# A change to a kernel

A Trainium2 kernel in raw Bass. Each change is traced through the code before it is run; then its result is given, and at the end why.

## The inputs

From the reference program:

~~~python
D_MODEL = 1024
BATCH = 1
SEQ = 128
DEPTH = 1
DEC_BATCH = 1
DEC_SEQ = 512
PAST_LEN = 128
GRID_W = 64
EPS = 1e-6
FOURIER_GROUPS = 8
FOURIER_GROUP_DIM = 128
FOURIER_DIM = FOURIER_GROUPS * FOURIER_GROUP_DIM
D_INNER = 2 * D_MODEL
HEAD_DIM = 64
N_HEADS = D_INNER // HEAD_DIM
N_GROUPS = 4
HEADS_PER_GROUP = N_HEADS // N_GROUPS
D_STATE = 128
GN = N_GROUPS * D_STATE
CONV_DIM = D_INNER + 2 * GN
CONV_W = 5
CHUNK = 128
COL_Z = FOURIER_DIM
COL_XBC = COL_Z + D_INNER
COL_DT = COL_XBC + CONV_DIM
COL_GATE = COL_DT + 2 * N_HEADS
D_IN_PROJ = COL_GATE + 2 * D_MODEL
PEER_HEADS = 8
N_KEYS = 128
N_EXPERTS = N_KEYS * N_KEYS
D_KEY = 256
HALF_KEY = D_KEY // 2
TOPK = 16
TOKEN_BLOCK = 128
kernel_name = 'hybrid_fnet_ssd_peer_diffusion_step'
_drawn_inputs = setup_inputs
def setup_inputs(seed: int = 0) -> dict:
    key = jax.random.key(seed)
    ks = jax.random.split(key, 32)
    f32 = jnp.float32
    nrm = lambda k, shape, s: jax.random.normal(k, shape, f32) * s
    dt0 = jnp.exp(jax.random.uniform(ks[14], (DEPTH, 2, N_HEADS), f32, np.log(1e-3), np.log(1e-1)))
    return {
        'x_prompt': nrm(ks[0], (BATCH, SEQ, D_MODEL), 1.0),
        'x_sample': nrm(ks[1], (DEC_BATCH, DEC_SEQ, D_MODEL), 1.0),
        'state_ssd': nrm(ks[2], (DEC_BATCH, DEPTH, 2, N_HEADS, HEAD_DIM, D_STATE), 0.1),
        'c': nrm(ks[3], (DEC_BATCH, D_MODEL), 1.0),
        'c_ctx': nrm(ks[4], (D_MODEL,), 1.0),
        'w_ada': nrm(ks[5], (DEPTH, D_MODEL, 6 * D_MODEL), 0.3 * D_MODEL ** -0.5),
        'b_ada': nrm(ks[6], (DEPTH, 6 * D_MODEL), 0.02),
        'norm_mix_pre': 1.0 + nrm(ks[7], (DEPTH, D_MODEL), 0.02),
        'norm_mix_post': 1.0 + nrm(ks[8], (DEPTH, D_MODEL), 0.02),
        'norm_ffn_pre': 1.0 + nrm(ks[9], (DEPTH, D_MODEL), 0.02),
        'norm_ffn_post': 1.0 + nrm(ks[10], (DEPTH, D_MODEL), 0.02),
        'w_in': nrm(ks[11], (DEPTH, D_MODEL, D_IN_PROJ), D_MODEL ** -0.5),
        'w_conv': nrm(ks[12], (DEPTH, CONV_W, CONV_DIM), CONV_W ** -0.5),
        'b_conv': nrm(ks[13], (DEPTH, CONV_DIM), 0.02),
        'a_log': jnp.log(jax.random.uniform(ks[15], (DEPTH, 2, N_HEADS), f32, 1.0, 16.0)),
        'dt_bias': dt0 + jnp.log(-jnp.expm1(-dt0)),
        'd_skip': 1.0 + nrm(ks[16], (DEPTH, 2, N_HEADS), 0.1),
        'ssd_norm': 1.0 + nrm(ks[17], (DEPTH, D_INNER), 0.02),
        'w_fourier': nrm(ks[18], (DEPTH, FOURIER_DIM, D_MODEL), FOURIER_DIM ** -0.5),
        'w_ssd_out': nrm(ks[19], (DEPTH, D_INNER, D_MODEL), D_INNER ** -0.5),
        'w_out': nrm(ks[20], (DEPTH, D_MODEL, D_MODEL), D_MODEL ** -0.5),
        'peer_query': nrm(ks[21], (DEPTH, D_MODEL, PEER_HEADS * D_KEY), D_MODEL ** -0.5),
        'peer_sub_keys': nrm(ks[22], (DEPTH, PEER_HEADS, 2, N_KEYS, HALF_KEY), HALF_KEY ** -0.5),
        'peer_u': nrm(ks[23], (DEPTH, N_EXPERTS, D_MODEL), D_MODEL ** -0.5),
        'peer_v': nrm(ks[24], (DEPTH, N_EXPERTS, D_MODEL), D_MODEL ** -0.5),
    }
def setup_inputs(seed=0):
    import zlib
    import numpy as np
    out = dict(_drawn_inputs(seed))
    spreads = {}
    factors = {'state_ssd': 3.555,
     'norm_mix_post': 4.766,
     'norm_ffn_post': 8.0,
     'd_skip': 2.868,
     'ssd_norm': 4.597}
    for name, (base, spread) in spreads.items():
        noise = np.random.default_rng([zlib.crc32(name.encode()), seed]).standard_normal(out[name].shape)
        drawn = base * np.exp(spread * noise) if base else spread * noise
        out[name] = __import__('jax').numpy.asarray(drawn.astype(out[name].dtype))
    for name, factor in factors.items():
        out[name] = (out[name] * factor).astype(out[name].dtype)
    return out
~~~

## The kernel

This version passes the check below. Parts that the changes do not touch are left out, as marked.

~~~python
from contextlib import ExitStack, contextmanager
import numpy as np
import concourse.bass as bass
from concourse import mybir
from concourse.bass import ds
F32 = mybir.dt.float32
BF16 = mybir.dt.bfloat16
U32 = mybir.dt.uint32
I32 = mybir.dt.int32
ACT = mybir.ActivationFunctionType
ALU = mybir.AluOpType
AX = mybir.AxisListType
P = 128
D = 1024
KT = D // P
# ... lines 16 to 23 left out
COL_Z, COL_X = 1024, 3072
# ... lines 25 to 28 left out
PH, TOPK, NKEY = 8, 16, 128
# ... lines 30 to 35 left out
JOB_ADA, JOB_XBC, JOB_U, JOB_TAIL = 0, 12, 20, 22
CTX, LAT4 = (0,), (1, 2, 3, 4)
STAGES = ("GB0", "SO0", "SO1", "GB1", "SO2", "SO3", "WO0", "WO1")
TAIL = ([("c", n) for n in ("Z0", "Z1", "Z2", "Z3", "FO0", "FO1", "GA0", "GA1") + STAGES]
# ... lines 40 to 43 left out
JOB = {job: JOB_TAIL + i for i, job in enumerate(TAIL)}
def product_numbers():
    q, first = 10, {}
    for who, name in TAIL:
# ... lines 48 to 51 left out
Q = product_numbers()
def q_end(who, name):
    return Q[who, name] + len(TILES[who])
def gate_numbers():
    n, first = 0, {}
    for who, name in TAIL:
        if name[:2] in ("Z0", "Z1", "Z2", "Z3", "GA", "SO"):
            first[who, name] = n
            n += len(TILES[who])
    return first
G = gate_numbers()
def g_end(who, name):
    return G[who, name] + len(TILES[who])
# ... lines 65 to 77 stand in the diff
CSTEPS = PH * TOPK + LEAD
WITH = {"FO1": (1, 1, 1, 1), "GA0": (1, 1, 1, 1), "GA1": (1, 1, 1, 1), "Z0": (2, 2, 2, 2), "Z1": (2, 2, 2, 2),
        "Z2": (2, 2, 2, 2), "Z3": (2, 2, 2, 2), "GB0": (3, 3, 3, 3), "SO0": (2, 2, 2, 2), "SO1": (2, 2, 2, 2),
        "GB1": (3, 3, 3, 3), "SO2": (2, 2, 2, 2), "SO3": (2, 2, 2, 2), "WO0": (2, 2, 2, 2), "WO1": (2, 2, 2, 2)}
TOPS_AT = {2: 2, 8: 3, 14: 4, 20: 5, 26: 6, 32: 7}
def gates_before():
    at, done, s = {}, 0, 0
    for name, counts in WITH.items():
        for i, n in enumerate(counts):
            at[name, i] = []
            while done >= TOPK * (s + 1):
                at[name, i].append(s)
                s += 1
            done += n
    return at, s, done
GATES, GATES_DONE, STEPS_DONE = gates_before()
PICKS = PH * TOPK
APART, WHOLE = (1, 2), (3, 4)
GATHERED = 3 * PICKS
U_SLOT = [k % 4 for k in range(PICKS + 32)] + [2 + k % 4 for k in range(PICKS + 32, GATHERED)]
V_SLOT = [k % 4 for k in range(GATHERED)]
def turns(slots):
    seen, number, before = {}, [], []
    for k, slot in enumerate(slots):
        before.append(seen.get(slot, (0, None))[1])
        seen[slot] = (seen.get(slot, (0, None))[0] + 1, k)
        number.append(seen[slot][0])
# ... lines 105 to 107 left out
APART_LEAD = 40
ASTEPS = 2 * PICKS + APART_LEAD
CTX_BESIDE = (5, 5, 5, 5, 4, 4, 0, 0)
APART_BESIDE = (0, 0, 0, 0, 0, 4, 8, 8)
APART_TOP_BESIDE = {3: 0, 5: 1, 7: 2}
APART_TOP_AT = {16 * n - 9: n for n in range(3, 2 * PH)}
APART_EARLY = 20
# ... lines 115 to 122 stand in the diff
NSLOT = 6
BLOCKS = ([("u", i) for i in FIRST_ORDER]
          + [blk for i in SECOND_ORDER for blk in (("v", i), ("u", HALF + i))]
          + [("v", HALF + i) for i in SECOND_ORDER])
B_SLOT = ([n % NSLOT for n in range(HALF)] + [n % NSLOT for n in range(2 * HALF)] + [n % NSLOT for n in range(HALF)])
B_TURN, B_BEFORE = turns(B_SLOT)
B_NUMBER = {blk: n for n, blk in enumerate(BLOCKS)}
U_ORDER = FIRST_ORDER + [HALF + i for i in SECOND_ORDER]
S_NUMBER = {i: n for n, i in enumerate(U_ORDER)}
# ... lines 132 to 134 left out
START_BETWEEN = START_1 + sum(APART_BUILD)
START_2 = START_BETWEEN + APART_BETWEEN
START_LAST = START_2 + sum(APART_BUILD)
def gates_of_apart():
    at = {}
    for n in range(2 * PH):
# ... lines 141 to 143 left out
        elif step < START_BETWEEN:
            where = ("build", 0, (step - START_1) * UNITS // sum(APART_BUILD))
        elif step < START_2:
            where = ("between", (step - START_BETWEEN) * HALF // APART_BETWEEN)
        elif step < START_LAST:
            where = ("build", 1, (step - START_2) * UNITS // sum(APART_BUILD))
        else:
            where = ("last",)
        at.setdefault(where, []).append(PH + n)
    return at
APART_GATES = gates_of_apart()
NORM_STEP = PICKS + APART_LEAD + 2
NORM_AT = (NORM_STEP - START_BETWEEN) * HALF // APART_BETWEEN
NORM_TOPS = PH + min(n for j, n in APART_TOP_AT.items() if j > PICKS + APART_LEAD)
RESULT_1_AT = NORM_STEP + 8
BESIDE = {2: 3, 5: 4, 8: 5}
THIRDS = (0, 3, 6, KT)
COPY_AT = {u + 1: i for u, i in BESIDE.items()}
CONV_AT = {2: 2, 4: 3, 7: 4}
SILU_AT = {1: 0, 2: 1, 3: 2, 5: 3, 8: 4}
FOURIER_BESIDE = {0: 3, 1: 4, 2: 5, 3: 6, 4: 7, 6: 8, 8: 9}
TURN = (4, 3, 2, 1, 0)
# ... lines 166 to 184 left out
        start, before = self.n, self.marks
# ... lines 186 to 190 left out
def layer_kernel(nc, a, outs):
    y_out, st_out = outs
    with ExitStack() as ctx:
# ... lines 194 to 197 left out
        bank = [ctx.enter_context(nc.psum_tensor(f"bank{i}", [P, 512], F32)) for i in range(8)]
# ... lines 199 to 217 left out
        KB = 256
# ... lines 219 to 227 left out
        ring = [at(20 + 16 * s, 16 * KB) for s in range(2)]
# ... lines 229 to 271 left out
        h2Tp = [at(kb, KT * 2 * P).rearrange("p (k t) -> p k t", k=KT) for kb in (52, 150)]
        keys_l = at(60, 16 * P).rearrange("p (i n) -> p i n", i=16)
        qTl = [at(100 + i, 2 * P) for i in range(8)]
# ... lines 275 to 283 left out
        def m_lhs(t):
            return (lambda k: mTc[:, k, :]) if t == 0 else (lambda k: mTl[:, k, (t - 1) * P:t * P])
# ... lines 286 to 289 left out
        def mix(t):
            return mix_c if t == 0 else mix_l[:, t - 1, :]
# ... lines 292 to 299 left out
        pv_c, pv_a = at(135.25, D), [at(16, D), at(178, D)]
# ... lines 301 to 314 left out
        scratch = at(118, 6 * KB)
        sw, sw2 = (at(118 + i, 256).rearrange("p (h n) -> p h n", h=2) for i in range(2))
# ... lines 317 to 331 left out
        def s(name):
            if name not in S:
                S[name] = sem(name)
            return S[name]
# ... lines 336 to 358 left out
        def _(sp):
# ... lines 360 to 366 left out
            def load(n, src, cols, first=False, k=KT, off=0):
# ... lines 368 to 371 left out
                sp.dma_start(dst, src).then_inc(w_in[n % 2 if isinstance(n, int) else load.slot], 16)
# ... lines 373 to 391 left out
            def group_states(g, next_weights):
                next_weights()
                wait_alone(sp, s("y_full"), g * 10 + 1)
                wait_alone(sp, s("tr_free"), g * XB_UNITS + T_XB)
# ... lines 396 to 408 left out
            def slot_free(n):
                if n - 2 < JOB_TAIL:
                    sp.wait_ge(s("w_free"), n - 1)
                    return
                who, name = TAIL[n - 2 - JOB_TAIL]
                if name[0] == "Q" and who == "c":
# ... lines 415 to 420 stand in the diff
                n, j = JOB[who, name], int(name[-1])
                slot_free(n)
                wide = slice(512 * j, 512 * j + 512)
                src = {"Z": lambda: win[:, :, COL_Z + 512 * j:COL_Z + 512 * j + 512],
                       "FO": lambda: wf[:, :, wide],
                       "GA": lambda: win[:, :, COL_GATE + 512 * j:COL_GATE + 512 * j + 512],
                       "GB": lambda: win[:, :, COL_GATE + D + 512 * j:COL_GATE + D + 512 * j + 512],
                       "SO": lambda: wso[:, :, 256 * j:256 * j + 256],
                       "WO": lambda: wo[:, :, wide],
                       "Q": lambda: wq[:, :, wide]}[name[:-1]]()
                k, cols = (16, 256) if name[:2] == "SO" else (KT, 512)
                sp.dma_start(ring[n % 2].rearrange("p (k c) -> p k c", k=k)[:, :, 0:cols], src).then_inc(w_in[n % 2], 16)
# ... lines 433 to 450 left out
            sp.wait_ge(s("tm_full"), q_end("l", "GB1"))
# ... lines 452 to 454 left out
            sp.wait_ge(s("tr_full"), T_ML + 8)
# ... lines 456 to 458 left out
            sp.wait_ge(s("tm_full"), q_end("l", "WO1"))
            sp.dma_start(keys_l, a["keys"]).then_inc(s("keys_l_in"), 16)
# ... lines 461 to 473 left out
            def load_block(n):
                kind, i = BLOCKS[n]
                block_free(n)
                if HALF <= n < HALF + NSLOT and B_SLOT[n] >= 4:
                    sp.wait_ge(s("g_full"), UNITS)
                if 3 * HALF <= n < 3 * HALF + NSLOT and B_SLOT[n] >= 4:
                    sp.wait_ge(s("g_full"), 2 * UNITS)
                src = a["peer_ut"][i] if kind == "u" else a["peer_v"][NKEY * i:NKEY * i + NKEY, :]
                sp.dma_start(blocks[B_SLOT[n]], src).then_inc(b_in[B_SLOT[n]], 16)
# ... lines 483 to 487 left out
        def _(pe):
            for nm in ("y_full",):
                pe.nop().then_inc(s(nm), 1)
            mm = nc.tensor.matmul
            def need(n):
                pe.wait_ge(w_in[n % 2], loaded(n))
# ... lines 494 to 513 left out
            def transpose_unit(u, blocks, bk=None):
                if not isinstance(u, int) or u >= 2:
                    pe.wait_ge(s("tr_free"), u - 1)
                b = bank[5 + (u % 2 if bk is None else bk)]
                for i, blk in enumerate(blocks):
                    last = nc.tensor.transpose(b[:, i * P:(i + 1) * P], blk, ident)
                last.then_inc(s("tr_full"), 1)
# ... lines 521 to 547 left out
            pe.wait_ge(s("tr_free"), T_XB)
# ... lines 549 to 560 left out
            mm(bank[0][:, 0:320], ones, dA.rearrange("p t h -> p (t h)"), start=True, stop=True).then_inc(s("cs_full"), 1)
            pe.wait_ge(s("identb_ready"), 1)
            def fourier_tile(q):
# ... lines 564 to 568 left out
                if q >= 2:
                    pe.wait_ge(s("tm_free"), q - 1)
# ... lines 571 to 574 left out
                last.then_inc(s("tm_full"), 1)
                if t == NT - 1:
                    pe.wait_ge(s("tm_full"), q + 1)
                    pe.nop().then_inc(s("w_free"), 1)
            def scan_group(g, overlap):
                def beside(i):
                    xbc_tile(g + 1, i) if overlap else fourier_tile(i)
# ... lines 582 to 595 left out
                pe.wait_ge(s("tr_free"), g * XB_UNITS + T_XB + 7)
                for k, (d, c) in enumerate(STATES):
# ... lines 598 to 602 left out
                    mm(bank[k % 2][:, :], Btok[:, c, :], xd[:, k, :], start=True, stop=True).then_inc(s("st_full"), 1)
# ... lines 604 to 656 left out
            def job(who, name, lhs, k_tiles=KT, cols=512):
                need(JOB[who, name])
                w = ring[JOB[who, name] % 2].rearrange("p (k c) -> p k c", k=k_tiles)
                for i, t in enumerate(TILES[who]):
                    q, rows_of = Q[who, name] + i, lhs(t)
                    pe.wait_ge(s("tm_free"), q - 4)
                    for k in range(k_tiles):
                        last = mm(bank[q % 5][:, 0:cols], rows_of(k), w[:, k, :], start=(k == 0), stop=(k == k_tiles - 1))
                    last.then_inc(s("tm_full"), 1)
# ... lines 666 to 679 left out
            pe.wait_ge(s("tm_free"), 10)
            for j in range(4):
                job("c", f"Z{j}", h_lhs)
            pe.wait_ge(s("tm_free"), q_end("c", "Z3"))
            pe.wait_ge(s("posm_in"), 32)
            pe.wait_ge(s("chm_in"), 16)
            def over_positions(f):
# ... lines 687 to 690 left out
                half = Us[f // 4]
# ... lines 692 to 724 left out
            pe.wait_ge(s("tr_free"), T_YC + 4)
# ... lines 726 to 735 left out
            pe.wait_ge(s("tr_free"), T_MC + 2)
# ... lines 737 to 739 left out
            pe.wait_ge(s("h2_ready"), 1)
            for h in range(2):
                transpose_unit(T_HC + h, [h2c[:, (4 * h + i) * P:(4 * h + i + 1) * P] for i in range(4)])
            pe.wait_ge(s("tr_free"), T_HC + 2)
            pe.wait_ge(s("tm_free"), q_end("l", "FO0"))
# ... lines 745 to 778 left out
            job("l", "GB0", h_lhs)
            turn_y(3)
            pe.wait_ge(s("tr_free"), T_YL + 16)
            job("l", "SO0", y_lhs, 16, 256)
            job("l", "SO1", y_lhs, 16, 256)
            job("l", "GB1", h_lhs)
            job("l", "SO2", y_lhs, 16, 256)
            job("l", "SO3", y_lhs, 16, 256)
            row_units(8, (0, 1, 2, 3), 1)
            pe.wait_ge(s("row_free"), 16)
            for t in LAT4:
                pe.wait_ge(s("gt_used"), G["l", "SO3"] + t)
                for h in range(2):
# ... lines 792 to 806 stand in the diff
                    pe.wait_ge(s("fq_out"), n - 3)
                w = ring[JOB["l", f"Q{half // 4}"] % 2].rearrange("p (k c) -> p k c", k=KT)
                c0 = half % 4 * P
                for k in range(KT):
                    last = mm(bank[n % 4][:, 0:2 * P], w[:, k, c0:c0 + P], h2Tp[1 - pair][:, k, :],
                              start=(k == 0), stop=(k == KT - 1))
# ... lines 813 to 834 stand in the diff
                n, number = S_NUMBER[i], B_NUMBER["u", i]
                pe.wait_ge(b_in[B_SLOT[number]], 16 * B_TURN[number])
                if n >= 2:
                    pe.wait_ge(s("s_out"), n - 1)
                ut = blocks[B_SLOT[number]].rearrange("p (k j) -> p k j", k=KT)
                for k in range(KT):
                    last = mm(bank[4 + n % 2][:, 0:2 * P], ut[:, k, :], h2Tp[1][:, k, :], start=(k == 0), stop=(k == KT - 1))
                last.then_inc(s("s_full"), 1)
            def turn_tables():
                pe.wait_ge(s("gw_done"), 1)
                for w, table in enumerate((ij_w[0], ij_w[1], d_w)):
# ... lines 846 to 868 left out
            pe.wait_ge(s("fs_out"), 2 * PH)
# ... lines 870 to 876 left out
            pe.wait_ge(s("g_done"), UNITS)
# ... lines 878 to 882 left out
            pe.wait_ge(s("g_done"), 2 * UNITS)
# ... lines 884 to 886 left out
        def _(act):
# ... lines 888 to 892 left out
            def take_ada(n):
                act.wait_ge(s("w_free"), n + 1)
                A(adar[0:2, 512 * n:512 * n + 512], bank[n % 2][0:2, :], ACT.Copy).then_inc(s("ada_rows"), 1)
# ... lines 896 to 898 left out
            for t in range(NT):
                act.wait_ge(s("x_ready"), t) if t else act.wait_ge(s("x_in"), 16 * NT)
                A(sq[:, t * D:(t + 1) * D], x0[:, t, :], ACT.Square, accum_out=stat[:, t:t + 1]).then_inc(s("ssq1"), 1)
# ... lines 902 to 915 left out
            def into_cin(g, i):
# ... lines 917 to 920 left out
                A(cin[:, i % 2, 134:646], bank[2][:, :], ACT.Copy).then_inc(s("ch_free"), 1)
            def silu(g, i, first=False):
                act.wait_ge(s("conv_done"), g * 6 + i + 1)
                if i == 0 and not first:
                    act.wait_ge(s("tr_full"), g * XB_UNITS + T_XB)
# ... lines 926 to 931 left out
            def take(q, dst, func, cols=512, **kw):
                act.wait_ge(s("tm_full"), q + 1)
                A(dst, bank[q % 5][:, 0:cols], func, **kw).then_inc(s("tm_free"), 1)
            def take_fourier(q):
                j, t = divmod(q, NT)
                act.wait_ge(s("tm_full"), q + 1)
                if q == 1:
                    act.wait_ge(s("cst_out"), NG * 32 + 16)
                A(Us[j][:, t, :], bank[2 + q % 2][:, :], ACT.Copy).then_inc(s("tm_free"), 1)
            def scan_exps(g, overlap):
# ... lines 942 to 946 left out
                else:
                    act.wait_ge(s("tr_full"), g * XB_UNITS + T_XB + NT)
# ... lines 949 to 951 left out
                A(cbT[:, 4, :], bank[7][:, 0:P], ACT.Copy).then_inc(s("cb_done"), 1)
# ... lines 953 to 987 left out
            def square(n, src, col, dst=None):
                if n >= 3:
                    act.wait_ge(s("sq_done"), n - 2)
                A(dump[n % 2] if dst is None else dst, src, ACT.Square, accum_out=stat[:, col:col + 1]).then_inc(s("sq_done"), 1)
# ... lines 992 to 994 left out
            def square_y(t, j):
                act.wait_ge(s("gt_used"), G["l" if t else "c", f"Z{j}"] + (t if t else 1))
                square(SQ_Y[t, j], Y[:, j, t, :], 10 + 4 * t + j)
            def take_so(who, name):
                for i, t in enumerate(TILES[who]):
                    between(who, name, i)
                    n = G[who, name] + i
                    act.wait_ge(s("gt_used"), n - 3)
                    take(Q[who, name] + i, gt[:, n % 4, 0:256], ACT.Copy, 256, scale=stat[:, 30 + t:31 + t])
            def take_gb(who, name, before):
                for i, t in enumerate(TILES[who]):
                    between(who, name, i)
                    if before:
                        act.wait_ge(s("gt_used"), G[who, before] + i + 1)
# ... lines 1009 to 1019 stand in the diff
                if item >= PH:
                    e, g_ = entries(DTAB, item * TOPK, TOPK), entries(WTAB, item * TOPK, TOPK)
                    A(e, e, ACT.Exp, accum_out=esum_a[:, item - PH:item - PH + 1])
                    A(g_, g_, ACT.Gelu_apprx_tanh).then_inc(s("ge_done"), 1)
                    return
                if item:
                    act.wait_ge(s("w_done"), item)
                A(ex, entries(DTAB, item * TOPK, TOPK), ACT.Exp, accum_out=esum)
                A(ge, dots[item % 2], ACT.Gelu_apprx_tanh).then_inc(s("ge_done"), 1)
            def between(who, name, i):
                if who == "l":
                    for item in GATES.get((name, i), []):
                        gates(item)
            for j in range(4):
                gate("c", f"Z{j}", 0, ACT.Silu)
            for f in range(KT):
# ... lines 1036 to 1039 left out
                A(Pq[:, f % 2, 0, P:TOK], bank[5][:, :], ACT.Copy).then_inc(s("d1_act"), 1)
# ... lines 1041 to 1063 left out
            for j in range(4):
                act.wait_ge(s("ch_full"), 6 * NG + j + 1)
                A(qTc[:, 4 * j:4 * j + 4, :], bank[j % 2][:, :].rearrange("p (i t) -> p i t", i=4),
                  ACT.Copy).then_inc(s("ch_free"), 1)
            for u in range(4):
                act.wait_ge(s("sc_full"), u + 1)
                A(score_c[:, 512 * u:512 * u + 512], bank[(2, 3, 4, 7)[u]][:, :], ACT.Copy).then_inc(s("sc_free"), 1)
# ... lines 1071 to 1077 left out
            for j in range(4):
                for i in range(4):
                    between("l", f"Z{j}", i)
                    gate("l", f"Z{j}", i, ACT.Silu)
                if j:
                    for t in LAT4:
                        square_y(t, j - 1)
            for t in LAT4:
                square_y(t, 3)
            root(slice(31, 35), ROOT_Y["l"])
            act.wait_ge(s("topk_done"), PH)
            take_gb("l", "GB0", None)
            act.wait_ge(s("rstdy"), 2)
            take_so("l", "SO0")
            take_so("l", "SO1")
            take_gb("l", "GB1", "SO1")
# ... lines 1094 to 1116 stand in the diff
                    A(qTl[n % 8], bank[n % 4][:, 0:2 * P], ACT.Copy).then_inc(s("fq_out"), 1)
            def take_scores(h):
                act.wait_ge(s("fs_full"), 2 * h + 1)
                A(score_w[:, :, 256 * h:256 * h + 256], bank[4 + (2 * h) % 4][:, :].rearrange("p (t n) -> p t n", t=2),
                  ACT.Copy).then_inc(s("fs_out"), 1)
                act.wait_ge(s("fs_full"), 2 * h + 2)
                for t in range(2):
                    last = A(score_a[PH * t + h], bank[4 + (2 * h + 1) % 4][:, 256 * t:256 * t + 256], ACT.Copy)
                last.then_inc(s("fs_out"), 1)
            def tile_norm(n, src, out):
                ch(A(out, src, ACT.Square, accum_out=pstat[:, n, 0:1]))
                A(pstat[:, n, 1:2], pstat[:, n, 0:1], ACT.Sqrt, bias=eps[:], scale=1.0 / D).then_inc(s("pv_done"), 1)
            yv = y_out.rearrange("(t p) c -> p t c", p=P)
            def store(t, turn):
# ... lines 1131 to 1139 stand in the diff
                        gates(item)
            take_scores(PH - 1)
            def take_s(n, i):
                act.wait_ge(s("s_full"), n + 1)
                if i >= HALF:
                    act.wait_ge(s("av_done"), i - HALF + 1)
                elif i == 32:
                    act.wait_ge(s("topw_done"), 2 * PH)
                elif i == 48:
                    act.wait_ge(s("u_used"), PICKS + 30)
                A(Aw[:, i % HALF, :], bank[4 + n % 2][:, 0:2 * P], ACT.Gelu_apprx_tanh).then_inc(s("s_out"), 1)
            for n, i in enumerate(FIRST_ORDER):
                take_s(n, i)
                if n == 30:
                    act.wait_ge(s("vc_used"), PICKS)
                    tile_norm(0, pv_c, h2c)
                if n == 46:
                    act.wait_ge(s("topw_done"), 2 * PH)
# ... lines 1158 to 1164 left out
            A(turned_w[:, 2, :], bank[7][:, 0:2 * P], ACT.Copy).then_inc(s("tw_out"), 1)
            act.wait_ge(s("tw_out"), 1)
            def weigh_i(g, u):
                act.wait_ge(s("ieq_done"), UNITS * g + u + 1)
                for t in range(UNIT):
                    one = hot_i[u % 2][:, t, :]
                    last = A(one, one, ACT.Copy, scale=turned_w[:, 2, UNIT * u + t:UNIT * u + t + 1])
                last.then_inc(s("ihot_done"), 1)
            for u in range(UNITS):
                weigh_i(0, u)
                for item in APART_GATES.get(("build", 0, u), []):
                    gates(item)
            for n, i in enumerate(SECOND_ORDER):
                take_s(HALF + n, HALF + i)
                for item in APART_GATES.get(("between", n), []):
                    gates(item)
                if n == NORM_AT:
                    act.wait_ge(s("vc_used"), 2 * PICKS)
                    act.wait_ge(s("topk_done"), NORM_TOPS)
                    tile_norm(1, pv_a[0], scratch[:, 0:D])
            for u in range(UNITS):
                weigh_i(1, u)
                if u == UNITS // 4:
                    store(1, 2)
                for item in APART_GATES.get(("build", 1, u), []):
                    gates(item)
            for item in APART_GATES.get(("last",), []):
                gates(item)
            act.wait_ge(s("vc_used"), 3 * PICKS)
            act.wait_ge(s("topk_done"), 3 * PH)
            tile_norm(2, pv_a[1], scratch[:, 0:D])
            store(2, 3)
            act.wait_ge(s("av_done"), NKEY)
            for t in range(2):
                for half in range(2):
                    last = A(scratch[:, 512 * half:512 * half + 512], bank[2 * t + half][:, :], ACT.Square,
                             accum_out=pstat[:, 3 + t, 2 * half:2 * half + 1])
# ... lines 1202 to 1204 left out
            for t in range(2):
                act.wait_ge(s("pv_done"), 4 + t)
                A(pstat[:, 3 + t, 3:4], pstat[:, 3 + t, 1:2], ACT.Sqrt, bias=eps[:], scale=1.0 / D).then_inc(s("pv_done"), 1)
            store(3, 4)
            store(4, 5)
        @block.gpsimd
        def _(pool):
            TT = nc.gpsimd.tensor_tensor
            with pool.Fori(0, NG) as g:
# ... lines 1214 to 1216 left out
                for k, (d, c) in enumerate(STATES):
                    if k < 4:
                        wait_alone(pool, s("tr_free"), g * XB_UNITS + T_XB + TURN.index(c) + 1)
# ... lines 1220 to 1243 left out
            def v_row(k):
                if V_BEFORE[k] is not None:
                    pool.wait_ge(s("vc_used"), V_BEFORE[k] + 1)
# ... lines 1247 to 1250 left out
            for j in range(CSTEPS):
                if j < PICKS:
                    if j % TOPK == 0:
                        pool.wait_ge(s("topk_done"), j // TOPK + 1)
                    u_row(j)
                if j == LEAD - 1:
                    pool.wait_ge(s("tm_full"), q_end("l", "FO1"))
# ... lines 1258 to 1260 left out
            def rows_of_apart(n):
                for _ in range(n):
# ... lines 1263 to 1265 left out
                    if j < 2 * PICKS:
                        if j % TOPK == 0:
                            pool.wait_ge(s("topk_done"), PH + j // TOPK + 1)
# ... lines 1269 to 1282 left out
        def _(dve):
            for nm in ("y_free",):
                dve.nop().then_inc(s(nm), 1)
            V = nc.vector
            TT, TS, STT, CP = V.tensor_tensor, V.tensor_scalar, V.scalar_tensor_tensor, V.tensor_copy
# ... lines 1288 to 1295 left out
            CP(maskb[:], shp[:, 4:6, :]).then_inc(s("identb_ready"), 1)
# ... lines 1297 to 1318 left out
            for t in range(NT):
                who = 1 if t else 0
                for h in range(2):
                    u = T_NORM1 + 2 * t + h
                    dve.wait_ge(s("tr_full"), u + 1)
# ... lines 1324 to 1327 left out
                    last.then_inc(s("tr_free"), 1)
# ... lines 1329 to 1371 left out
            def scan_group(g, overlap):
                CP(selg[:], selb[:, ds(g * HG, HG)]).then_inc(s("dAg_ready"), 1)
                for n, t in enumerate(TURN):
                    dve.wait_ge(s("tr_full"), g * XB_UNITS + T_XB + n + 1)
                    CP(xtok[:, t, :], bank[5 + n % 2][:, :]).then_inc(s("tr_free"), 1)
                convolve(g, 5)
                dve.wait_ge(s("tr_full"), g * XB_UNITS + T_XB + 6)
                CP(Btok[:, 0:4, :], bank[6][:, :].rearrange("p (t c) -> p t c", t=4)).then_inc(s("tr_free"), 1)
                dve.wait_ge(s("tr_full"), g * XB_UNITS + T_XB + 7)
                CP(Btok[:, 4, :], bank[5][:, 0:P]).then_inc(s("tr_free"), 1)
# ... lines 1382 to 1386 left out
                dve.wait_ge(s("tr_free"), g * XB_UNITS + T_XB + 7)
                for k, (d, c) in enumerate(STATES):
# ... lines 1389 to 1395 left out
                    else:
                        dve.wait_ge(s("st_full"), g * 8 + k + 1)
                        CP(cst[:, d, :], bank[k % 2][:, :]).then_inc(s("st_free"), 1)
# ... lines 1399 to 1435 left out
            CP(csT[0:96, 4].rearrange("p d l -> p (d l)"), bank[6][0:96, :].bitcast(BF16)[:, 0:2 * P]).then_inc(s("csT_ready"), 1)
# ... lines 1437 to 1439 left out
            def times_z(who, j):
                for i, t in enumerate(TILES[who]):
                    n = G[who, f"Z{j}"] + i
                    dve.wait_ge(s("tm_free"), Q[who, f"Z{j}"] + i + 1)
# ... lines 1444 to 1446 left out
            def times_ga(who, j):
                for i, t in enumerate(TILES[who]):
                    n = G[who, f"GA{j}"] + i
                    dve.wait_ge(s("tm_free"), Q[who, f"GA{j}"] + i + 1)
# ... lines 1451 to 1453 left out
            def turned(u, dst, j):
                dve.wait_ge(s("tr_full"), u + 1)
                for i in range(4):
                    last = TS(dst[:, i, :], bank[5 + u % 2][:, i * P:(i + 1) * P], ssdn[:, 4 * j + i:4 * j + i + 1], None, ALU.mult)
                last.then_inc(s("tr_free"), 1)
            def merge(who, name):
                j = int(name[-1])
                for i, t in enumerate(TILES[who]):
                    n = G[who, name] + i
                    dve.wait_ge(s("tm_free"), Q[who, name] + i + 1)
# ... lines 1464 to 1468 left out
            def take_rows(u, kinds, who):
                for kind in kinds:
                    for h in range(2):
                        dve.wait_ge(s("row_full"), u + 1)
                        CP(rows[kind][who][:, 512 * h:512 * h + 512], bank[6 + h][:, :]).then_inc(s("row_free"), 1)
# ... lines 1474 to 1478 left out
            def rstd_y(first, end, turn):
                dve.wait_ge(s("sq_done"), max(SQ_Y[t, 3] for t in range(first, end)))
                cols = stat[:, 30 + first:30 + end]
                ch(V.tensor_reduce(cols, stat[:, 10 + 4 * first:10 + 4 * end].rearrange("p (t j) -> p t j", j=4), AX.X, ALU.add))
                TS(cols, cols, 1.0 / DI, EPS, ALU.mult, ALU.add).then_inc(s("var"), 1)
# ... lines 1484 to 1490 stand in the diff
                rstd(cols, D, ROOT_M[t])
                ch(STT(mix(t), mix(t), cols, row(0, t), ALU.mult, ALU.mult))
                TT(x1(t), x1(t), mix(t), ALU.add).then_inc(s("x1_done"), 1)
            def make_h2(t, tmp_, dst):
                dve.wait_ge(s("sq_done"), SQ_X[t])
                rstd(stat[:, 51 + t:52 + t], D, ROOT_N[t])
                ch(STT(tmp_, x1(t), stat[:, 51 + t:52 + t], row(1, t), ALU.mult, ALU.mult))
                TT(dst, tmp_, row(2, t), ALU.add).then_inc(s("h2_ready"), 1)
            def best16(vals, idx, src, src2):
                ch(V.max(vals[:, 0:8], src))
                V.max_index(idx[:, 0:8], vals[:, 0:8], src)
                ch(V.match_replace(src2, vals[:, 0:8], src, LOWEST))
                ch(V.max(vals[:, 8:16], src2))
                ch(V.max_index(idx[:, 8:16], vals[:, 8:16], src2))
            def top(item):
                t, h = divmod(item, PH)
                if t in APART:
                    dve.wait_ge(s("fs_out"), 2 * h + 2)
                if t in WHOLE:
# ... lines 1510 to 1519 stand in the diff
                      v16[:, 16:32].unsqueeze(1).broadcast_to([P, 16, 16]), ALU.add))
                best16(tv, tp, cand, cand2)
                over = entries(DTAB, item * TOPK, TOPK) if t not in WHOLE else d_w[:, t - 3, TOPK * h:TOPK * h + TOPK]
                TS(over, tv, tv[:, 0:1], None, ALU.subtract)
                TS(tij[:, 0:16], tp, 4, None, ALU.logical_shift_right)
                ch(TS(tij[:, 16:32], tp, 15, None, ALU.bitwise_and))
                ch(CP(tijf, tij))
# ... lines 1527 to 1536 left out
                else:
                    STT(entries(IDX, item * TOPK, TOPK), pick[:, 0:16], float(NKEY), pick[:, 16:32],
                        ALU.mult, ALU.add).then_inc(s("topk_done"), 1)
            def u_dot(k):
                item, m = divmod(k, TOPK)
# ... lines 1542 to 1546 left out
            def weights(item):
                dve.wait_ge(s("ge_done"), item + 1)
                if item < PH:
                    ch(V.reciprocal(erec, esum))
                    STT(entries(WTAB, item * TOPK, TOPK), ge, erec, ex, ALU.mult, ALU.mult).then_inc(s("w_done"), 1)
# ... lines 1552 to 1555 left out
            def v_add(k):
# ... lines 1557 to 1559 left out
                if k % PICKS == 0:
                    TS(pv, vrow[slot], w, None, ALU.mult).then_inc(s("vc_used"), 1)
                else:
                    dve.wait_ge(s("vc_used"), k)
                    STT(pv, vrow[slot], w, pv, ALU.mult, ALU.add).then_inc(s("vc_used"), 1)
            def context_step(j):
                if j < PH * TOPK:
                    u_dot(j)
                if LEAD - 1 <= j < CSTEPS - 1 and j % TOPK == LEAD - 1 - TOPK:
                    weights(j // TOPK - 1)
                    dve.wait_ge(s("w_done"), j // TOPK)
# ... lines 1571 to 1580 left out
            def beside(who, name, i):
                if who == "l":
                    context_steps(WITH[name][i])
# ... lines 1584 to 1586 left out
            for f in range(KT):
# ... lines 1588 to 1591 left out
                CP(Pq[:, f % 2, 1, P:TOK], bank[6][:, :]).then_inc(s("d1_dve"), 1)
                if f:
                    dve.wait_ge(s("d2_full"), f)
                    CP(FT[:, f - 1, 0:P], bank[2 + (f - 1) % 2][:, 0:P])
                    CP(FT[:, f - 1, P:TOK], bank[(f - 1) % 2][:, :]).then_inc(s("d2_free"), 1)
            dve.wait_ge(s("d2_full"), KT)
            CP(FT[:, KT - 1, 0:P], bank[2 + (KT - 1) % 2][:, 0:P])
            CP(FT[:, KT - 1, P:TOK], bank[(KT - 1) % 2][:, :]).then_inc(s("d2_free"), 1)
# ... lines 1600 to 1608 left out
            for h in range(2):
                dve.wait_ge(s("tr_full"), T_MC + h + 1)
                CP(mTc[:, 4 * h:4 * h + 4, :],
                   bank[5 + (T_MC + h) % 2][:, :].rearrange("p (k t) -> p k t", k=4)).then_inc(s("tr_free"), 1)
# ... lines 1613 to 1615 left out
            for h in range(2):
                dve.wait_ge(s("tr_full"), T_HC + h + 1)
                CP(h2Tc[:, 4 * h:4 * h + 4, :],
                   bank[5 + (T_HC + h) % 2][:, :].rearrange("p (k t) -> p k t", k=4)).then_inc(s("tr_free"), 1)
# ... lines 1620 to 1640 left out
            for i in range(4):
                beside("l", "GB0", i)
            merge("l", "SO0")
            merge("l", "SO1")
            for i in range(4):
                beside("l", "GB1", i)
            merge("l", "SO2")
            merge("l", "SO3")
            take_rows(8, (0, 1, 2, 3), 1)
            for u in range(8):
                t, h = divmod(u, 2)
# ... lines 1652 to 1667 stand in the diff
                for _ in range(n):
                    j = next(asteps, None)
                    if j is None:
                        return
                    if j < 2 * PICKS:
                        u_dot(PICKS + j)
                    if j >= APART_LEAD:
                        if j % TOPK == APART_LEAD % TOPK:
                            weights(PH + (j - APART_LEAD) // TOPK)
                        v_add(PICKS + j - APART_LEAD)
                    if j in APART_TOP_AT:
                        if APART_TOP_AT[j] == NORM_TOPS - PH:
# ... lines 1680 to 1683 left out
            def result(t, pv, gain, done, n):
                dve.wait_ge(s("pv_done"), done)
# ... lines 1686 to 1688 left out
            def weigh_whole():
# ... lines 1690 to 1693 left out
                TT(by_head, by_head, sums_w.unsqueeze(2).broadcast_to([P, 2 * PH, TOPK]), ALU.mult).then_inc(s("gw_done"), 1)
            def equal_i(g, u):
# ... lines 1696 to 1701 left out
                if u < 2:
                    dve.wait_ge(s("s_full"), HALF * (g + 1))
                    if g:
                        dve.wait_ge(s("av_done"), HALF * g)
# ... lines 1706 to 1708 left out
            def gate_unit(g, u):
                n = UNITS * g + u
                dve.wait_ge(s("g_full"), n + 1)
                if u == 0:
                    dve.wait_ge(s("s_out"), HALF + HALF * g)
# ... lines 1714 to 1741 left out
            for t in WHOLE:
# ... lines 1743 to 1749 left out
                TT(x1(t), pv_a[0], x1(t), ALU.add).then_inc(s("out_ready"), 1)
# ... lines 1751 to 1809 left out
~~~

## The check

Each version is built for the chip and then run in the instruction-level simulator with its race detector on. The run must end, and the outputs must be finite and agree with the reference within bounds. A version can fail by a data race, a semaphore race, a deadlock, NaN or inf, wrong values, a read of memory that it has not written, or a refusal by the build. The simulator fills memory that was never written with NaN and refuses most reads of bytes that still belong to an earlier tile. The race detector takes semaphore waits and drains, with what follows from them, as order. Queue order serves between TensorE's matmuls and transposes, except in the row-tile case below; on another engine it does not order a compute instruction's write after an earlier compute instruction's read, whatever the distance. It also counts as data races, when nothing orders them, two engines on one PSUM bank and 32-partition quadrant, reads included; two matmuls from different row tiles of one tiling mode into one bank and quadrant; and two Pool instructions in which different Q7 cores both read or both write the same 16 partitions, the cores being counted from each operand's start partition. A wait on an engine's compute instruction covers its earlier compute instructions. Most reads of SBUF or PSUM bytes last written under another tensor's name are refused, padding included.

## Change 1, to the kernel above

~~~diff
--- before.py
+++ after.py
@@ -65,13 +65,18 @@
 SQ_Y = {(0, j): j + 1 for j in range(4)}
 SQ_Y.update({(t, j): 8 + 4 * j + t - 1 for j in range(4) for t in LAT4})
 SQ_M = {(0, 0): 5, (0, 1): 6}
-SQ_M.update({(t, 0): 23 + t for t in LAT4})
-SQ_M.update({(t, 1): 26 + 2 * t for t in LAT4})
 SQ_X = {0: 7}
-SQ_X.update({t: 27 + 2 * t for t in LAT4})
+WO_ORDER = (3, 4, 1, 2)
+for n_, t_ in enumerate(WO_ORDER):
+    SQ_M[t_, 0], SQ_M[t_, 1], SQ_X[t_] = 24 + 3 * n_, 25 + 3 * n_, 26 + 3 * n_
 ROOT_Y = {"c": 1, "l": 4}
-ROOT_M = {0: 2, 1: 5, 2: 7, 3: 9, 4: 11}
-ROOT_N = {0: 3, 1: 6, 2: 8, 3: 10, 4: 12}
+ROOT_M, ROOT_N = {0: 2}, {0: 3}
+for n_, t_ in enumerate(WO_ORDER):
+    ROOT_M[t_], ROOT_N[t_] = 5 + 2 * n_, 6 + 2 * n_
+def out_product(t, j):
+    return Q["l", "WO0"] + 2 * WO_ORDER.index(t) + j
+def query_unit(half, pair):
+    return half + 2 * pair if half < 2 else 2 * half + pair
 T_NORM1, T_XB, T_YC, T_MC, T_HC, T_YL, T_ML, T_HL = 0, 10, 38, 42, 44, 46, 62, 70
 XB_UNITS = 7
 LEAD = 20
@@ -115,8 +120,8 @@
 SOFTMAX_AT = 8
 UNITS = 32
 UNIT = 8
-APART_BUILD = [1 + u % 2 for u in range(UNITS)]
-APART_BETWEEN = 86
+APART_BUILD = [int(u % 8 in (1, 4, 7)) for u in range(UNITS)]
+APART_BETWEEN = 112
 HALF = NKEY // 2
 FIRST_ORDER = list(range(0, 32)) + list(range(56, 64)) + list(range(32, 56))
 SECOND_ORDER = list(range(HALF))
@@ -415,6 +420,8 @@
                     sp.wait_ge(s("ch_full"), 6 * NG + int(name[1]) + 1)
                 elif name[0] == "Q":
                     sp.wait_ge(s("fq_full"), 8 * int(name[1]) + 8)
+                elif who == "l" and name[:2] == "WO":
+                    sp.wait_ge(s("tm_full"), q_end("l", "WO1"))
                 else:
                     sp.wait_ge(s("tm_full"), q_end(who, name))
             def load_tail(who, name):
@@ -792,15 +799,28 @@
                     transpose_unit(T_ML + 2 * (t - 1) + h,
                                    [a_l[:, t - 1, (4 * h + i) * P:(4 * h + i + 1) * P] for i in range(4)])
             pe.wait_ge(s("tr_free"), T_ML + 8)
-            for j in range(2):
-                job("l", f"WO{j}", m_lhs)
-            for t in LAT4:
-                pe.wait_ge(s("h2_ready"), t + 1)
+            def out_of_tile(t):
+                for j in range(2):
+                    need(JOB["l", f"WO{j}"])
+                    w = ring[JOB["l", f"WO{j}"] % 2].rearrange("p (k c) -> p k c", k=KT)
+                    q, rows_of = out_product(t, j), m_lhs(t)
+                    pe.wait_ge(s("tm_free"), q - 4)
+                    for k in range(KT):
+                        last = mm(bank[q % 5][:, :], rows_of(k), w[:, k, :], start=(k == 0), stop=(k == KT - 1))
+                    last.then_inc(s("tm_full"), 1)
+            def turn_h2(n):
+                t = WO_ORDER[n]
+                pe.wait_ge(s("h2_ready"), n + 2)
                 src = h2a[:, t - 1, :] if t in APART else mix(t)
                 for h in range(2):
-                    transpose_unit(T_HL + 2 * (t - 1) + h, [src[:, (4 * h + i) * P:(4 * h + i + 1) * P] for i in range(4)])
+                    transpose_unit(T_HL + 2 * n + h, [src[:, (4 * h + i) * P:(4 * h + i + 1) * P] for i in range(4)])
+            for n in range(4):
+                out_of_tile(WO_ORDER[n])
+                if n >= 2:
+                    turn_h2(n - 2)
+            turn_h2(2)
             def queries(half, pair):
-                n = 2 * half + pair
+                n = query_unit(half, pair)
                 if half % 4 == 0 and pair == 0:
                     need(JOB["l", f"Q{half // 4}"])
                 if n >= 4:
@@ -813,22 +833,28 @@
                 last.then_inc(s("fq_full"), 1)
             def scores(h):
                 for pair in range(2):
-                    pe.wait_ge(s("fq_out"), 4 * h + pair + 3)
+                    pe.wait_ge(s("fq_out"), query_unit(2 * h + 1, pair) + 1)
                     if h >= 2:
                         pe.wait_ge(s("fs_out"), 2 * (h - 2) + pair + 1)
                     for t in range(2):
                         for i in range(2):
                             last = mm(bank[4 + (2 * h + pair) % 4][:, (2 * t + i) * P:(2 * t + i + 1) * P],
-                                      qTl[(4 * h + 2 * i + pair) % 8][:, t * P:t * P + P], keys_l[:, 2 * h + i, :],
+                                      qTl[query_unit(2 * h + i, pair) % 8][:, t * P:t * P + P], keys_l[:, 2 * h + i, :],
                                       start=True, stop=True)
                     last.then_inc(s("fs_full"), 1)
+            pe.wait_ge(s("tm_free"), q_end("l", "WO1"))
+            pe.wait_ge(s("tr_free"), T_HL + 4)
+            queries(0, 0)
+            queries(1, 0)
+            turn_h2(3)
             pe.wait_ge(s("tr_free"), T_HL + 8)
-            pe.wait_ge(s("tm_free"), q_end("l", "WO1"))
+            queries(0, 1)
+            queries(1, 1)
             pe.wait_ge(s("keys_l_in"), 16)
-            for half in range(2 * PH):
+            for half in range(2, 2 * PH):
                 queries(half, 0)
                 queries(half, 1)
-                if half >= 2 and half % 2 == 0:
+                if half % 2 == 0:
                     scores(half // 2 - 1)
             scores(PH - 1)
             def s_block(i):
@@ -1009,11 +1035,12 @@
                     take(Q[who, name] + i, sB(t, slice(0, 512)), ACT.Sigmoid)
             def take_wo(who, name, t, i):
                 j = int(name[-1])
-                act.wait_ge(s("tm_full"), Q[who, name] + i + 1)
-                square(SQ_M[t, j], bank[(Q[who, name] + i) % 5][:, :], 36 + 2 * t + j)
-                take(Q[who, name] + i, mix(t)[:, 512 * j:512 * j + 512], ACT.Copy)
+                q = out_product(t, j) if t else Q[who, name]
+                act.wait_ge(s("tm_full"), q + 1)
+                square(SQ_M[t, j], bank[q % 5][:, :], 36 + 2 * t + j)
+                take(q, mix(t)[:, 512 * j:512 * j + 512], ACT.Copy)
             def square_x1(t):
-                act.wait_ge(s("x1_done"), t + 1)
+                act.wait_ge(s("x1_done"), WO_ORDER.index(t) + 2 if t else 1)
                 square(SQ_X[t], x1(t), 51 + t, mix(t))
             def gates(item):
                 act.wait_ge(s("u_used"), (item + 1) * TOPK)
@@ -1094,23 +1121,30 @@
             take_so("l", "SO2")
             take_so("l", "SO3")
             act.wait_ge(s("row_free"), 16)
-            for i, t in enumerate(LAT4):
-                between("l", "WO0", i)
-                take_wo("l", "WO0", t, i)
-            for i, t in enumerate(LAT4):
-                between("l", "WO1", i)
-                take_wo("l", "WO1", t, i)
+            def take_h2(n):
+                t = WO_ORDER[n]
+                for h in range(2):
+                    u = T_HL + 2 * n + h
+                    act.wait_ge(s("tr_full"), u + 1)
+                    A(h2Tp[t // 2 - (t % 2 == 0)][:, 4 * h:4 * h + 4, (t + 1) % 2 * P:((t + 1) % 2 + 1) * P],
+                      bank[5 + u % 2][:, :].rearrange("p (k t) -> p k t", k=4), ACT.Copy).then_inc(s("tr_free"), 1)
+            def norms_of(n):
+                t = WO_ORDER[n]
                 root(slice(46 + t, 47 + t), ROOT_M[t])
                 square_x1(t)
                 root(slice(51 + t, 52 + t), ROOT_N[t])
-            for u in range(8):
-                t, h = divmod(u, 2)
-                act.wait_ge(s("tr_full"), T_HL + u + 1)
-                A(h2Tp[t // 2][:, 4 * h:4 * h + 4, t % 2 * P:(t % 2 + 1) * P],
-                  bank[5 + (T_HL + u) % 2][:, :].rearrange("p (k t) -> p k t", k=4), ACT.Copy).then_inc(s("tr_free"), 1)
-            def take_queries(half):
-                for pair in range(2):
-                    n = 2 * half + pair
+            for n, t in enumerate(WO_ORDER):
+                between("l", "WO0", n)
+                take_wo("l", "WO0", t, n)
+                between("l", "WO1", n)
+                take_wo("l", "WO1", t, n)
+                norms_of(n)
+                if n >= 2:
+                    take_h2(n - 2)
+            take_h2(2)
+            def take_queries(half, pairs=(0, 1)):
+                for pair in pairs:
+                    n = query_unit(half, pair)
                     act.wait_ge(s("fq_full"), n + 1)
                     if n >= 8:
                         act.wait_ge(s("fs_full"), 2 * ((n - 8) // 4) + 2)
@@ -1131,9 +1165,14 @@
                 act.wait_ge(s("out_ready"), turn)
                 nc.scalar.dma_start(yv[:, t, :], x1(t)).then_inc(s("out_done"), 16)
             late = list(range(GATES_DONE, PH))
-            for half in range(2 * PH):
+            take_queries(0, (0,))
+            take_queries(1, (0,))
+            take_h2(3)
+            take_queries(0, (1,))
+            take_queries(1, (1,))
+            for half in range(2, 2 * PH):
                 take_queries(half)
-                if half >= 2 and half % 2 == 0:
+                if half % 2 == 0:
                     take_scores(half // 2 - 1)
                 if half == 8:
                     for item in late:
@@ -1484,7 +1523,7 @@
                 dve.wait_ge(s("std"), turn)
                 V.reciprocal(cols, cols).then_inc(s("rstdy"), 1)
             def add_mix(t):
-                dve.wait_ge(s("tm_free"), (q_end("l", "WO0") if t else Q["c", "WO1"]) + (t if t else 1))
+                dve.wait_ge(s("tm_free"), (out_product(t, 1) if t else Q["c", "WO1"]) + 1)
                 dve.wait_ge(s("sq_done"), SQ_M[t, 1])
                 cols = stat[:, 46 + t:47 + t]
                 ch(TT(cols, stat[:, 36 + 2 * t:37 + 2 * t], stat[:, 37 + 2 * t:38 + 2 * t], ALU.add))
@@ -1510,10 +1549,10 @@
                     dve.wait_ge(s("fs_out"), 2 * h + 1)
                 src = (score_c[:, h * 256:h * 256 + 256] if t == 0 else score_a[item - PH] if t in APART
                        else score_w[:, t - 3, h * 256:h * 256 + 256])
-                ch(CP(sw, src.rearrange("p (h n) -> p h n", h=2)))
+                src = src.rearrange("p (h n) -> p h n", h=2)
                 for half in range(2):
                     best16(v16[:, 16 * half:16 * half + 16], i16[:, 16 * half:16 * half + 16],
-                           sw[:, half, :], sw2[:, half, :])
+                           src[:, half, :], sw2[:, half, :])
                 CP(i16f, i16)
                 ch(TT(cand.rearrange("p (a b) -> p a b", a=TOPK),
                       v16[:, 0:16].unsqueeze(2).broadcast_to([P, 16, 16]),
@@ -1652,16 +1691,15 @@
                 dve.wait_ge(s("tr_full"), T_ML + u + 1)
                 CP(mTl[:, 4 * h:4 * h + 4, t * P:(t + 1) * P],
                    bank[5 + (T_ML + u) % 2][:, :].rearrange("p (k t) -> p k t", k=4)).then_inc(s("tr_free"), 1)
-            for i in range(4):
-                beside("l", "WO0", i)
             dve.wait_ge(s("x1_in"), 16)
             dve.wait_ge(s("pos1_in"), 16)
             for t in LAT4:
                 last = TT(x1(t), x1(t), pos1[:, t - 1, :], ALU.add)
             ch(last)
-            for t in LAT4:
+            for n, t in enumerate(WO_ORDER):
+                beside("l", "WO0", n)
                 add_mix(t)
-                beside("l", "WO1", t - 1)
+                beside("l", "WO1", n)
                 make_h2(t, mix(t), h2a[:, t - 1, :] if t in APART else mix(t))
             asteps = iter(range(ASTEPS))
             def apart_steps(n):
~~~

### Trace

1. Hunks in order.
 - Tables: `SQ_M`, `SQ_X`, `ROOT_M`, `ROOT_N` renumbered by `WO_ORDER = (3, 4, 1, 2)`; `out_product` and `query_unit` are new.
 - `APART_BUILD` becomes 0/1 entries, `APART_BETWEEN` 86 to 112.
 - `slot_free`: a WO slot waits on `tm_full` q_end("l","WO1").
 - PE: the two WO jobs become `out_of_tile`, interleaved with `turn_h2` (banks 0 to 4 and 5, 6); queries of halves 0 and 1 reordered; `scores` indices follow.
 - ACT: `take_wo` and `square_x1` renumbered; `take_h2`, `norms_of` and the interleaved loop; `take_queries` reordered.
 - DVE: `add_mix` wait; `top` reads scores directly, without the copy into `sw`; WO0 and WO1 `beside` calls interleaved.

2. Do the square numbers match the ACT order? `SQ_Y` ends at 8+12+3 = 23. For tile 3 the order is `take_wo` WO0 (24), WO1 (25), `square_x1` (26). Last tile 2: 33, 34, 35. Roots are 5, 6 up to 11, 12, alternating root of the mix and root of x1 as `norms_of` issues them. Closed.

3. Does the product order agree? Let b = Q["l","WO0"]. PE issues b, b+1 for tile 3, up to b+6, b+7 for tile 2. ACT takes `out_product(t, j)` in the same order. The PE wait `tm_free` >= q-4 means bank q%5 was drained of product q-5. `add_mix(t)` waits for `out_product(t, 1) + 1`, so both halves are copied. The `sq_done` wait covers both squares. Closed.

4. Can a ring slot be overwritten? Q0 goes into WO0's slot and Q1 into WO1's. Both now wait for `tm_full` at q_end("l","WO1"), after the last read of either weight. Until then neither `w_in` passes the value that `need` wants. Q2 waits `fq_full` >= 8; Q0 covers halves 0 to 3, units 0, 2, 1, 3, 4, 5, 6, 7, which is eight units. Closed.

5. Does `h2Tp` receive the right tiles? For t=3: 3//2-0 = 1, columns 0 to 127. For t=4: 2-1 = 1, columns 128 to 255. For t=1: 0, first half; t=2: 1-1 = 0, second half. `queries(half, 0)` reads `h2Tp[1]` after `tr_free` T_HL+4, that is tiles 3 and 4. `queries(.., 1)` follows T_HL+8. `turn_h2(n)` waits `h2_ready` n+2, one for context plus n+1. These close. `take_h2(0)` now writes `h2Tp[1]` at KB 150 while WO matmuls may still read `mTl`; the address of `mTl` is left out, so this stays open.

6. `scores(h)` waits `query_unit(2h+1, pair)+1`. For h=0: pair 0 waits 2 and reads units 0 and 1; pair 1 waits 4 and reads units 2 and 3. For h=1: unit 6 gives 7 and reads 4 and 6. `qTl` reuse at n=8 waits `fs_full` 2, where both score pairs of head 0 are done. Closed.

7. `top` without the copy: `best16` reads `src` for max, max_index and match_replace, and writes only `v16`, `i16` and `sw2`, so `src` is not destroyed. `src[:, half, :]` is a 128-wide view. Closed.

8. Do the context steps and gates still agree after interleaving? ACT calls `between("l", "WO0", n)` and `between("l", "WO1", n)`, and `GATES` is still computed in dict order: all four WO0 entries, then all four WO1 entries. Running `done` by hand: FO1 4, GA0 8, GA1 12, Z0 20, Z1 28, Z2 36, Z3 44, GB0 56, SO0 64, SO1 72, GB1 84, SO2 92, SO3 100, WO0 108. Before ("WO1", 0) it is 108, before ("WO1", 1) 110, before ("WO1", 2) 112. Item 6 needs 16*7 = 112, so `GATES["WO1", 2] = [6]`. Item 5 (96) sits at ("SO3", 2), outside the change.

9. What has DVE done when ACT meets that gate? ACT at n=2 (tile 1) runs `between("l","WO0",2)`, which is empty, takes b+4, then runs `between("l","WO1",2)`. That calls `gates(6)`, whose first line is `act.wait_ge(s("u_used"), (item + 1) * TOPK)`, 112. It comes before `take_wo("l","WO1",1,2)`, which drains b+5.
 DVE enters the WO stage with 100 steps. It runs WO0,0 (102), `add_mix(3)`, WO1,0 (104), `make_h2(3)`, WO0,1 (106), `add_mix(4)`, WO1,1 (108), `make_h2(4)`, WO0,2 (110), and then `add_mix(1)`. That begins with `dve.wait_ge(s("tm_free"), out_product(1, 1) + 1)`, b+6.
 Each step is one `u_dot(j)`, so `u_used` stands at 110.

10. Can either side move? ACT needs 112 uses; the next two steps are in `beside("l","WO1",2)`, after `add_mix(1)` on the same DVE stream. DVE needs `tm_free` b+6, which only ACT's `take` of b+5 gives, after `gates(6)` on the same ACT stream. That is a cycle of two.
 In the old order DVE ran WO0 whole (108), then WO1,0 and WO1,1 (112), before `add_mix(3)` asked for product i=2, and so it closed exactly. The body of `u_dot` and parts of the DVE stream are left out; extra context steps there would break the cycle. However, `GATES` counts only `WITH`, and `beside` advances by exactly `WITH[name][i]`, so the printed lines leave no two spare steps.

11. Remaining place: `APART_BUILD` now sums to 12 per build, as `gates_of_apart` assumes through `sum(APART_BUILD)`. Steps fall at u = 1, 4, 7, 9 while the mapping gives units 0, 2, 5, 8, so a gate may be placed up to two units early. How far DVE runs ahead of `weigh_i`, and the offset of `step`, are in left-out lines. Open, and later in the program than step 10.

12. Weighing: the numbering, ring slots, transposes and query order close. The gate of item 6 meets a stream two context steps short, and ACT and DVE then wait on each other on every schedule. It comes before the query phase and the apart gates. The overlay in step 5 is only possible. The forecast is a deadlock in the output-product stage at the third tile.

Verdict before the run: it deadlocks (chance of passing: 10 in 100).

### Result

The version deadlocked.

~~~text
DeadlockException: Deadlock detected!
simulate(): machine quiescent with 21 timeline(s) still parked — deadlock:
  Core 0: DVE waits for ACT, ACT waits for DVE.
  The program has branches, so an instruction said to be still to come may never run.
  Core 0: DVE is stuck at I-14966 (EventSemaphore, just before kernel.py:1529): tm_free (Sem105) is 87 and must be >= 88. ACT I-7929 (Activation, kernel.py:960) would add 1, but comes 7 instructions after I-7922, where ACT is stuck; 2 more instructions would add to it.
  Core 0: ACT is stuck at I-7922 (EventSemaphore, just before kernel.py:1054)
~~~

## Trying a fix

Steps 8 to 10 found this fault: DVE parks at `tm_free` 87 of 88, the last product of tile 1, while ACT parks in `gates(6)` ahead of its drain. `gates_before` must count the WO steps interleaved, as both engines now issue them.

~~~diff
--- before.py
+++ after.py
@@ -88,11 +88,12 @@
 def gates_before():
     at, done, s = {}, 0, 0
-    for name, counts in WITH.items():
-        for i, n in enumerate(counts):
-            at[name, i] = []
-            while done >= TOPK * (s + 1):
-                at[name, i].append(s)
-                s += 1
-            done += n
+    order = [(name, i) for name in WITH if name[:2] != "WO" for i in range(4)]
+    order += [(f"WO{j}", i) for i in range(4) for j in range(2)]
+    for name, i in order:
+        at[name, i] = []
+        while done >= TOPK * (s + 1):
+            at[name, i].append(s)
+            s += 1
+        done += WITH[name][i]
     return at, s, done
 GATES, GATES_DONE, STEPS_DONE = gates_before()
~~~

The count before ("WO0", 3) is now 112, so `gates(6)` moves there. DVE reaches 112 in `beside("l", "WO1", 2)`, whose preceding `add_mix(1)` needs only products already drained. `weights(6)` runs at step 115, after that gate. `GATES_DONE` and `STEPS_DONE` stay 7 and 116. Remaining risks are the possible overlay of `h2Tp[1]` on `mTl` and the new apart counts, both resting on left-out lines; they keep the estimate below certainty. Chance of passing: 77 in 100.

The patched version deadlocked.

~~~text
DeadlockException: Deadlock detected!
simulate(): machine quiescent with 17 timeline(s) still parked — deadlock:
  core 0 I-11575: parked on SemWait { wait: SyncWait { sync_type: semaphore, id: 182, ant_name: Some("u_used"), wait_mode: sem_ge_imm, wait_value: Some(297), wait_reg: None }, receive_overhead_ns: 8 }
  core 0 I-17401: parked on SemWait { wait: SyncWait { sync_type: semaphore, id: 194, ant_name: Some("g_full"), wait_mode: sem_ge_imm, wait_value: Some(42), wait_reg: None }, receive_overhead_ns: 7 }
  core 0 I-17403: parked on DeviceAcquire { device: Engine { engine: DVE, component: WAIT_STAGE }, role: OTHER, parts: DeviceParts { mask: 65535, mode: 0 } }
  core 0 I-17404: parked on DeviceAcquire { device: Engine { engine: DVE, component: WAIT_STAGE }, role: OTHER, parts: DeviceParts { mask: 65535, mode: 0 } }
[cut]
~~~

### A second try, on top of the first

The first fault is gone: the run is past the output products, and a second one that it hid shows. The cut message has DVE at `g_full` 42, unit 9 of the second build, and a wait for `u_used` 297, so 168 apart steps are done. Build units 1, 4, 7 and 9 give four, so `START_2` is likely 164 and `START_BETWEEN` 52. Then `NORM_AT` is (170 - 52) * 64 // 112 = 67, which no n below `HALF` meets: `tile_norm(1)` is never issued. ACT likely stands in `store(1, 2)` after `weigh_i(1, 8)`, wanting the result of step 178, while DVE wants unit 9. `APART_BETWEEN = 112` with the shorter `APART_BUILD` set it off. A repair can bring steps 170 and 178 ahead of the norm and the store that use them; 126 keeps the light builds, where moving the norm and store would not.

~~~diff
--- before.py
+++ after.py
@@ -123,5 +123,5 @@
 UNIT = 8
 APART_BUILD = [int(u % 8 in (1, 4, 7)) for u in range(UNITS)]
-APART_BETWEEN = 112
+APART_BETWEEN = 126
 HALF = NKEY // 2
 FIRST_ORDER = list(range(0, 32)) + list(range(56, 64)) + list(range(32, 56))
~~~

With 126, `START_2` is likely 178 and `NORM_AT` 118 * 64 // 126 = 59, so `tile_norm(1)` is issued. Step 178 then falls at unit 1 of the second build, ahead of ACT's store at unit 8. The gate windows keep their order: the one for step 184 lands at unit 16 with its dots done. The risk is the inferred start of 40, the left-out placement of the result, and a race in the longer last stretch. Chance of passing: 76 in 100.

The patched version passed the check.

The pass confirms that the first patch and `APART_BETWEEN = 126` suffice together (the patched version was not run on a chip). It does not confirm the start of 40, which, like the place of the result, is a guess at left-out lines. The second try's "where moving the norm and store would not" is wrong: neither move touches `APART_BUILD`, so the light builds would stay. Both edits cure. Given up is the change's 112; `if n == NORM_AT` still skips silently.

## Why change 1 failed

A gate's place must be counted in the order in which DVE runs its steps. The rule comes from `gates` waiting on `u_used`, which DVE's stream raises. Before the change both engines ran all of WO0 and then WO1, which is the dict order that `gates_before` walked.

The second rule: a place computed from a step number must be one that the loop visits. `tile_norm(1)` is issued only at `n == NORM_AT`, so `NORM_AT` must stay below `HALF`, and the result that `store(1, 2)` sends must come before DVE needs a later `weigh_i`. With the inferred start of 40, the old builds of 48 steps and `APART_BETWEEN = 86` gave 82 * 64 // 86 = 61.

Semaphore waits that cannot be satisfied would hang a chip too (not run); the Trainium skill names them as a cause of kernel hangs.

The trace in hindsight. The forecast was right, and by the real cause: steps 8 to 10 decided it, and they hold. The first result settles step 10's doubt about unseen extra steps, since none broke the cycle. Step 5's overlay of `h2Tp` and `mTl` rested on a left-out address; the patched version leaves it as it is and passed. Step 11 looked at the new apart counts but tested only the gates. It did not test `NORM_AT` against `HALF`, nor `RESULT_1_AT` against the store at `UNITS // 4`, and the first try's run deadlocked in the second build. Its patch recounted the context steps only; the second try moved the start of that build.

To carry over. When two engines' loops are reordered or their step counts change, recompute every table and constant that places one engine's wait by counting the other's steps, in the new order. Check that each place lies inside its loop, and that at each wait the needed count precedes the other engine's next wait back.
